# Two-layer transformer trunk: feed-forward, attention and feed-forward with RMS normalisation

A Trainium2 kernel in raw Bass, and a series of changes to it. Each change is traced through the code, then its result is given.

sync streams 112 weight chunks from DRAM into the two slots of `raw`, each as a front part of 2048 columns and a back part of 1024. Each part is split into a rounded copy `whi`, made mostly by scalar, and a remainder `wlo`, subtracted by vector or gpsimd; tensor forms a weight product from three terms, high by high, high by low and low by high, accumulated in PSUM. Each of the `DEPTH` = 2 layers runs `ffn`, `mix` and `ffn`, with `norm` scaling the input of each stage and vector adding results into `X`. Chunk 0 is special: its front arrives in three loads counted by `lead_in`, and `lead` consumes it while vector splits the lower half and gpsimd the upper. Counting semaphores order everything: `hi_front` and `w_front` count one per front half, and `reload` overwrites a slot only after `w_front` and `w_back` show that it has been split.

## The inputs

The reference program's inputs, by name, type and shape:

~~~text
x: float32 [1, 256, 1024]
ffn1_norm: float32 [2, 1024]
ffn1_gate: float32 [2, 1024, 2816]
ffn1_up: float32 [2, 1024, 2816]
ffn1_down: float32 [2, 2816, 1024]
mix_norm: float32 [2, 1024]
w_in: float32 [2, 1024, 2768]
b_forget: float32 [2, 8]
ckv_norm: float32 [2, 128]
w_uk: float32 [2, 128, 8, 64]
w_uv: float32 [2, 128, 8, 64]
w_out: float32 [2, 1024, 1024]
ffn2_norm: float32 [2, 1024]
ffn2_gate: float32 [2, 1024, 2816]
ffn2_up: float32 [2, 1024, 2816]
ffn2_down: float32 [2, 2816, 1024]
rel_bias: float32 [32, 8]
final_norm: float32 [1024]
~~~

## The kernel

This version passes the check below. Parts that the changes do not touch are left out, as marked.

~~~python
from contextlib import ExitStack
import numpy as np
import concourse.bass as bass
from concourse import mybir
F32 = mybir.dt.float32
F32R = mybir.dt.float32r
BF16 = mybir.dt.bfloat16
ALU = mybir.AluOpType
ACT = mybir.ActivationFunctionType
P = 128
D = 1024
S = 256
S3 = 3 * P
DEPTH = 2
NB = S // P
KT = D // P
HD = 64
NH = 8
TOPK = S // 4
DFF = ((8 * D // 3 + P - 1) // P) * P
NF = DFF // P
NBUCKET = 32
MAXDIST = 128
EPS = 1e-6
NEG = -1e30
TAKEN = -3e38
LOWEST = -3.4e38
SCALE = HD ** -0.5
W_SCALE = NH ** -0.5
UNIT = 1024
FRONT = 2 * UNIT
CHUNK = 3 * UNIT
MIXC = 12
LC = 2 * NF + MIXC
NCHUNK = DEPTH * LC
TAB = 384
TINY = 8
KW = HD + 2 * NH
MIX_USED = [(KT * (P + KW), TINY), (FRONT, UNIT), (FRONT, UNIT), (FRONT, UNIT), (FRONT, UNIT), (FRONT, UNIT),
            (FRONT, TINY), (FRONT, UNIT), (UNIT, TINY), (FRONT, UNIT), (FRONT, UNIT), (UNIT, UNIT)]
NEXT = [(MIX_USED[0], MIX_USED[1][0]), ((FRONT, UNIT), FRONT)] * (DEPTH - 1) + [(MIX_USED[0], MIX_USED[1][0]), ((0, 0), 0)]
KI, QI, KA, QA, FX = 0, 1, 5, 9, 13
NFEAT = 21
NQI = KA - QI
NWIDE = 8
NTILE = 1 + NFEAT - QA - NWIDE
G_FFN1, G_MIX, G_FFN2, G_CKV, G_BF = 0, KT, 2 * KT, 3 * KT, 3 * KT + 1
NG = G_BF + NH
C_ID = 0
C_GN = C_ID + P
C_CM = C_GN + DEPTH * NG
C_NC = C_CM + S
C_U = C_NC + S3
NC = C_U + NB * S
C_OH = NC
def trunk(nc, x, stream, final_gain, consts, rel_bias, out, table):
    with ExitStack() as ctx:
        def sb(name, shape, dt=F32):
            return ctx.enter_context(nc.sbuf_tensor(name, shape, dt))
        def sems(names):
            return [ctx.enter_context(nc.semaphore(n)) for n in names.split()]
# ... lines 62 to 64 left out
        X = sb("X", [P, NB, D])
# ... lines 66 to 127 left out
        tri = cst[:, C_U:C_U + NB * S].rearrange("p (b t) -> p b t", b=NB)
        onehot = decay[0:NBUCKET, 0, :]
        rb = decay[0:NBUCKET, 1, 0:NH]
        onehot_r = ohi[0:NBUCKET, 0:2, :].rearrange("p a t -> p (a t)")[:, 0:TAB]
        rbhi, rblo = (olo[0:NBUCKET, 0, i * NH:(i + 1) * NH] for i in range(2))
        tab = prT[0:NH, 0, :]
        ps = ctx.enter_context(nc.psum_tensor("ps", [P, 8, 512], F32))
        GU = 4
        ROWS_FFN, ROWS_MIX = 2, 7
        CB = 2
        KIB = 0
        TABB = 3
        WARMB = 3
        WFB = 3
        SUM = 1
        LOGB, TURNB, PVB, FILLB, VALB = 6, 5, 4, 2, 0
        NPAIR = NH
        TILEB = 5, 4, 3, 2
        tlo = [t[:, i, :] for t in (ur, ht) for i in range(2)]
        tsum = [val[:, i // 2, D // 2 + i % 2 * S:D // 2 + (i % 2 + 1) * S] for i in range(4)]
        front_in, back_in = sems("front_in0 front_in1"), sems("back_in0 back_in1")
        lead_in, x_in = sems("lead_in0 lead_in1 lead_in2"), sems("x_in0 x_in1")
        lead_hi, id_in = sems("lead_hi id_in")
        table_in, const_in, rb_in, fgain_in = sems("table_in const_in rb_in fgain_in")
        table_out, bias_in, out_done = sems("table_out bias_in out_done")
        half_set, nident_set, rb_set, tab_mm, tab_sb = sems(
            "half_set nident_set rb_set tab_mm tab_sb")
        hi_front, hi_back = sems("hi_front hi_back")
# ... lines 156 to 178 left out
        def chunk(l, k, i=0):
            return l * LC + i * 2 + k
        def arrivals(l, k, i=0):
            return (l * (LC // 2) + i + (k // 2 + 1)) * 16
        def front_arrivals(l, k, i=0):
            return arrivals(l, k, i) if k % 2 else (l * (LC // 2) + i + k // 2) * 16
        block = ctx.enter_context(nc.Block())
        @block.sync
        def _(sp):
            sp.dma_start(X[:, 0, :], x[:, 0, :]).then_inc(x_in[0], 16)
            sp.dma_start(X[:, 1, :], x[:, 1, :]).then_inc(x_in[1], 16)
            for g, at in ((0, slice(0, 512)), (1, slice(512, UNIT)), (2, slice(UNIT, FRONT))):
                sp.dma_start(raw[:, 0, at], stream[0, :, at]).then_inc(lead_in[g], 16)
            def load_front(s, i):
                sp.dma_start(raw[:, s, 0:FRONT], stream[bass.ds(i * 2 + s, 1), :, 0:FRONT].rearrange(
                    "a p n -> (a p) n")).then_inc(front_in[s], 16)
            def load_back(s, i):
                sp.dma_start(raw[:, s, FRONT:CHUNK], stream[bass.ds(i * 2 + s, 1), :, FRONT:CHUNK].rearrange(
                    "a p n -> (a p) n")).then_inc(back_in[s], 16)
            def reload(i):
                for s in range(2):
                    sp.wait_ge(w_front, (i * 2 + s - 1) * 2)
                    load_front(s, i)
                    sp.wait_ge(w_back, i * 2 + s - 1)
                    load_back(s, i)
            load_front(1, 0)
            load_back(0, 0)
            load_back(1, 0)
            sp.dma_start(cst[:, C_CM:NC], consts[:, C_CM:NC]).then_inc(const_in, 16)
            reload(1)
            with sp.Fori(2, NCHUNK // 2) as i:
                reload(i)
            sp.wait_ge(fin_act, 1)
            sp.wait_ge(fin_out, 1)
            sp.dma_start(out[0, :, :], xn[:, 0, :]).then_inc(out_done, 16)
            sp.wait_ge(fin_out, 2)
            sp.dma_start(out[1, :, 0:512], xn[:, 1, 0:512]).then_inc(out_done, 16)
            sp.wait_ge(out_done, 16 * 3)
        @block.gpsimd
        def _(pool):
            nc.gpsimd.memset(mone[:], -1.0)
            nc.gpsimd.memset(mhalf[:], -0.5).then_inc(half_set, 1)
            pool.wait_ge(half_set, 1)
            def power(n):
                for b in range(NB):
                    pool.wait_ge(ms_out, n * NB + b + 1)
                    nc.gpsimd.tensor_tensor(rstd[:, b:b + 1], ms[:, b:b + 1], mhalf[:, b:b + 1],
                                            ALU.pow).then_inc(rstd_out, 1)
            def split_front(l, m, half):
                k = NF + m
                s, at = k % 2, slice(half * UNIT, (half + 1) * UNIT)
                pool.wait_ge(w_front, chunk(l, k) * 2 + half)
                pool.wait_ge(hi_front, chunk(l, k) * 2 + (half + 1))
                nc.gpsimd.tensor_tensor(wlo[:, s, at], raw[:, s, at], whi[:, s, at].bitcast(F32),
                                        ALU.subtract).then_inc(w_front, 1)
            def split_back(l, m):
                k = NF + m
                s, at = k % 2, slice(FRONT, CHUNK)
                pool.wait_ge(w_back, chunk(l, k))
                pool.wait_ge(hi_back, chunk(l, k) + 1)
                nc.gpsimd.tensor_tensor(wlo[:, s, at], raw[:, s, at], whi[:, s, at].bitcast(F32),
                                        ALU.subtract).then_inc(w_back, 1)
            def scale(l, t0, t1):
                for t in range(t0, t1):
                    pool.wait_ge(tsum_out, l * NWIDE + (t + 1))
                    nc.gpsimd.tensor_tensor(feat[:, QA + t, :], tsum[t % 4], rows[:, :], ALU.mult).then_inc(scaled_out, 1)
            def share(l, hh):
                n, s = l * 2 * NH + hh + 1, hh % 4
                pool.wait_ge(pr_out, n)
                nc.gpsimd.tensor_tensor(rinv[:, :, hh], rsum[:, :, hh], mone[:, :], ALU.pow).then_inc(rinv_out, 1)
                pool.wait_ge(rinv_out, n)
                for b, at, m in ((0, slice(0, P), P), (1, slice(P, S3), S)):
                    t = nc.gpsimd.tensor_tensor(pr[:, s, at], pr[:, s, at], rinv[:, b, hh:hh + 1].to_broadcast([P, m]),
                                                ALU.mult)
                t.then_inc(prn_out, 1)
            pool.wait_ge(rb_in, 16)
            pool.wait_ge(table_in, 16)
            nc.gpsimd.tensor_copy(rbhi, rb).then_inc(rb_set, 1)
            nc.gpsimd.tensor_copy(onehot_r, onehot).then_inc(rb_set, 1)
            pool.wait_ge(rb_set, 2)
            nc.gpsimd.tensor_tensor(rblo, rb, rbhi.bitcast(F32), ALU.subtract).then_inc(rb_set, 1)
            up = slice(UNIT, FRONT)
            pool.wait_ge(lead_in[2], 16)
            nc.gpsimd.tensor_copy(whi[:, 0, up], raw[:, 0, up]).then_inc(hi_front, 2)
            pool.wait_ge(hi_front, 2)
            pool.wait_ge(w_front, 1)
            nc.gpsimd.tensor_tensor(wlo[:, 0, up], raw[:, 0, up], whi[:, 0, up].bitcast(F32), ALU.subtract
                                    ).then_inc(w_front, 1)
            LAST = DEPTH * 3
            for l in range(DEPTH):
                power(l * 3)
                power(l * 3 + 1)
                pool.wait_ge(cms_out, l + 1)
                nc.gpsimd.tensor_tensor(crstd[:, :], cms[:, :], mhalf[:, :], ALU.pow).then_inc(crstd_out, 1)
                split_front(l, 4, 0)
                scale(l, 0, 1)
# ... lines 275 to 282 left out
                for hh in range(2 * NH):
                    share(l, hh)
                    if hh == 1:
                        pool.wait_ge(decay_in, (l + 1) * 16)
                        pool.wait_ge(const_in, 16)
                    if hh in (1, 3):
                        nc.gpsimd.tensor_tensor(decay[:, :, (hh - 1) * P:hh * P], decay[:, :, hh // 2 * P + P:hh // 2 * P + S],
                                                cmask[:, P:S].unsqueeze(1).to_broadcast([P, NH, P]), ALU.add
                                                ).then_inc(decay_set, 1)
                power(l * 3 + 2)
            pool.wait_ge(fgain_in, 16)
            pool.wait_ge(x_ready, LAST * 2 * NB + 2)
            nc.gpsimd.tensor_tensor(xg[0], X[:, 0, 512:D], fgain[:, 512:D], ALU.mult).then_inc(xg_out[0], 1)
            power(LAST)
        @block.scalar
        def _(act):
            def split_front(l, k, i=0, used=FRONT):
                act.wait_ge(front_in[k % 2], front_arrivals(l, k, i))
                for at in (slice(0, used // 2), slice(used // 2, used)):
                    nc.scalar.copy(whi[:, k % 2, at], raw[:, k % 2, at]).then_inc(hi_front, 1)
            def split_back(l, k, i=0, used=UNIT):
                act.wait_ge(back_in[k % 2], arrivals(l, k, i))
                nc.scalar.copy(whi[:, k % 2, FRONT:FRONT + used],
                               raw[:, k % 2, FRONT:FRONT + used]).then_inc(hi_back, 1)
            def squares(n, b):
                act.wait_ge(x_ready, n * (2 * NB) + (2 * b + 2))
                nc.scalar.activation(xn[:, b, :], X[:, b, :], ACT.Square,
                                     accum_out=ss[:, b:b + 1]).then_inc(ss_out, 1)
            def norm(n, g, l, first=False):
                squares(n, 0)
                if first:
                    act.wait_ge(id_in, 16)
                for k in range(KT):
                    if k % 2 == 0:
                        act.wait_ge(xt_mm, n * (KT // 2) + (k // 2 + 1))
                    nc.scalar.mul(xhi[:, k, :], ps[:, 4 + k // 2, S * (k % 2):S * (k % 2) + S],
                                  gains_all[:, l, g + k:g + k + 1]).then_inc(xhi_out, 1)
                squares(n, 1)
                if first:
                    act.wait_ge(hi_front, 2)
                    split_front(l, 1)
            def ffn(l, phase):
                k0 = phase * (NF + MIXC)
                def step(f, i=0, back=UNIT, front=FRONT):
                    s, n = f % 2, l * (2 * NF) + i * 2 + (phase * NF + f)
                    bank = GU + 2 * s
                    if f > 0:
                        act.wait_ge(gate_mm, n + 1)
                        nc.scalar.copy(glo[:, s, :], ps[:, bank, S:2 * S]).then_inc(glo_out, 1)
                    act.wait_ge(hg_out, n + 1)
                    nc.scalar.activation(sig[:, s, :], hg[:, s, :], ACT.Sigmoid).then_inc(sig_out, 1)
                    if 0 < f < NF - 1:
                        act.wait_ge(front_done, n + 1)
                        nc.scalar.copy(ulo[:, s, :], ps[:, bank + 1, S:2 * S]).then_inc(ulo_out, 1)
                    act.wait_ge(h_out, n + 1)
                    nc.scalar.copy(hhi[:, s, :], hf[:, s, :]).then_inc(hhi_out, 1)
                    if back:
                        if f > 0:
                            act.wait_ge(back_done, n)
                        split_back(l, k0 + f + 1, i, back)
                    if front:
                        act.wait_ge(front_done, n + 1)
                        split_front(l, k0 + f + 2, i, front)
                if (l, phase) == (0, 0):
                    act.wait_ge(tab_mm, 1)
                    nc.scalar.mul(tab, ps[0:NH, TABB, 0:TAB], 1.0 / SCALE).then_inc(tab_sb, 1)
                    act.wait_ge(tab_sb, 1)
                    act.dma_start(table[:, 0:TAB], tab).then_inc(table_out, 16)
                step(0)
                step(1)
                with act.Fori(0, NF // 2 - 2) as i:
                    step(2, i)
                    step(3, i)
                if (l, phase) == (0, 0):
                    act.wait_ge(table_out, 16)
                    act.dma_start(table[:, TAB:P * TAB].rearrange("h (p y) -> h p y", y=TAB),
                                  table[:, 0:TAB].unsqueeze(1).to_broadcast([NH, P - 1, TAB])).then_inc(table_out, 16)
                (front, back), after = NEXT[l * 2 + phase]
                step(NF - 2, front=front)
                step(NF - 1, back=back, front=after)
            def mix(l):
                def front(m):
                    split_front(l, NF + m, used=MIX_USED[m][0] if m < MIXC else FRONT)
                def back(m):
                    split_back(l, NF + m, used=MIX_USED[m][1] if m < MIXC else UNIT)
# ... lines 368 to 376 left out
                def out_high(p):
                    act.wait_ge(pv_mm, l * NPAIR + p + 1)
                    nc.scalar.copy(ohi[:, p, :], ps[:, PVB, 0:S]).then_inc(othi_out, 1)
                def query_out(j):
                    act.wait_ge(feat_mm, l * NFEAT + j + 1)
                    nc.scalar.copy(feat[:, j, :], ps[:, GU + j % 2, 0:S]).then_inc(qi_out, 1)
                if l == 0:
                    act.wait_ge(table_out, 32)
                    skew = table[:, P - 1:P - 1 + P * (TAB - 1)].rearrange("h (p y) -> p h y", y=TAB - 1)
                    act.dma_start(bias[:, :, :], skew[:, :, 0:S]).then_inc(bias_in, 16)
                    act.dma_start(fgain[:, :], final_gain).then_inc(fgain_in, 16)
                back(1)
                act.wait_ge(ct_out, l + 1)
                nc.scalar.activation(csq, ct, ACT.Square).then_inc(csq_out, 1)
                query_out(QI)
                act.wait_ge(c_mm, l + 1)
                front(2)
                act.wait_ge(az_out, l + 1)
                nc.scalar.activation(ez[:], az[:], ACT.Exp, scale=-1.0).then_inc(ez_out, 1)
                act.wait_ge(ez_out, l + 1)
                nc.scalar.activation(lz[:], ez[:], ACT.Ln, bias=1.0).then_inc(lz_out, 1)
                act.wait_ge(feat_mm, l * NFEAT + (KI + 1))
                back(2)
                query_out(QI + 1)
                act.wait_ge(cum_mm, l + 1)
                nc.scalar.mul(ncum, ps[0:NH, SUM, 0:S], -1.0 / SCALE).then_inc(ncum_out, 1)
                act.wait_ge(ncum_out, l + 1)
                act.wait_ge(bias_in, 16)
# ... lines 405 to 416 left out
                def key_out(j):
                    act.wait_ge(feat_mm, l * NFEAT + j + 1)
                    nc.scalar.copy(feat[:, j, :], ps[:, GU + j % 2, 0:S]).then_inc(ka_out, 1)
                def tile_low(t):
                    act.wait_ge(feat_mm, l * NFEAT + (QA + t + 1))
                    nc.scalar.copy(tlo[t % 4], ps[:, TILEB[t % 4], S:2 * S]).then_inc(tlo_out, 1)
                relu_head(0)
                relu_head(1)
# ... lines 425 to 507 left out
            for b in range(NB):
                for j in range(2):
                    at = slice(j * 512, (j + 1) * 512)
                    act.wait_ge(x_ready, n * 2 * NB + (2 * b + j + 1))
                    nc.scalar.activation(xn[:, b, at], X[:, b, at], ACT.Square, accum_out=ssh[:, b, j:j + 1]).then_inc(ss_out, 1)
            for b in range(NB):
                act.wait_ge(xg_out[b], 1)
                act.wait_ge(rstd_out, n * NB + b + 1)
                nc.scalar.mul(xn[:, b, 512:D], xg[b], rstd[:, b:b + 1]).then_inc(fin_act, 1)
            act.wait_ge(fin_act, 2)
            act.dma_start(out[1, :, 512:D], xn[:, 1, 512:D]).then_inc(out_done, 16)
        @block.tensor
        def _(pe):
            def three(out_, a, b, start, stop):
                nc.tensor.matmul(out_, a[0], b[0], start=start, stop=False)
                nc.tensor.matmul(out_, a[0], b[1], start=False, stop=False)
                return nc.tensor.matmul(out_, a[1], b[0], start=False, stop=stop)
            def wide(bank, a, k):
                nc.tensor.matmul(ps[:, bank, :], a[0], xboth[:, k, :], start=k == 0, stop=False)
                return nc.tensor.matmul(ps[:, bank, 0:S], a[1], xhi[:, k, :], start=False, stop=k == KT - 1)
            def first(pairs, n):
                for k in range(KT):
                    pe.wait_ge(xhi_out, n + k + 1)
# ... lines 531 to 538 left out
            def idle(n):
                for _ in range(n):
                    nc.tensor.matmul(ps[:, WARMB, 0:S], chi[:, 0:P], chi[:, :], start=True, stop=True)
            def lead(n):
                def lead_w(part, g, k):
                    return part[:, 0, g * UNIT + k * P:g * UNIT + (k + 1) * P]
                def gate_low(k):
                    nc.tensor.matmul(ps[:, 0, 0:S], lead_w(wlo, 0, k), xhi[:, k, :], start=False, stop=False)
                for k in range(KT):
                    if k % 4 == 0:
                        pe.wait_ge(lead_hi, k // 4 + 1)
                    pe.wait_ge(xhi_out, n + k + 1)
                    nc.tensor.matmul(ps[:, 0, 0:S], lead_w(whi, 0, k), xhi[:, k, :], start=k == 0, stop=False)
                    if k < KT // 2:
                        idle(1)
                    elif k < KT - 1:
                        pe.wait_ge(w_front, 1)
                        gate_low(2 * k - KT)
                        gate_low(2 * k - KT + 1)
                gate_low(KT - 2)
                gate_low(KT - 1)
                pe.wait_ge(hi_front, 2)
                for k in range(KT):
                    nc.tensor.matmul(ps[:, 1, 0:S], lead_w(whi, 1, k), xhi[:, k, :], start=k == 0, stop=False)
                for k in range(KT):
                    pe.wait_ge(xlo_out, n + k + 1)
                    if k == KT - 2:
                        pe.wait_ge(w_front, 2)
                        for m in range(KT):
                            nc.tensor.matmul(ps[:, 1, 0:S], lead_w(wlo, 1, m), xhi[:, m, :], start=False, stop=False)
                    last = [nc.tensor.matmul(ps[:, g, 0:S], lead_w(whi, g, k), xlo[:, k, :], start=False, stop=k == KT - 1)
                            for g in range(2)]
                return last
            def relative_bias():
                pe.wait_ge(rb_set, 3)
                nc.tensor.matmul(ps[0:NH, TABB, 0:TAB], rbhi, onehot_r, start=True, stop=False)
                nc.tensor.matmul(ps[0:NH, TABB, 0:TAB], rblo, onehot_r, start=False, stop=True).then_inc(tab_mm, 1)
            def w(s, at, n):
                return whi[:, s, at:at + n], wlo[:, s, at:at + n]
            def xt(k, b=None):
                at = slice(0, S) if b is None else slice(b * P, (b + 1) * P)
                return xhi[:, k, at], xlo[:, k, at]
            def front_here(l, k, i=0, half=1):
                pe.wait_ge(w_front, chunk(l, k, i) * 2 + (half + 1))
            def back_here(l, k, i=0):
                pe.wait_ge(w_back, chunk(l, k, i) + 1)
# ... lines 585 to 595 left out
            def spread(bank):
                for b in range(NB):
                    t = nc.tensor.matmul(ps[:, bank, b * P:(b + 1) * P], ones[:, :], diag[:, b, :], start=True, stop=True)
                return t
            def spread_rows(n, bank):
                pe.wait_ge(diag_out, n + 1)
                spread(bank).then_inc(rows_mm, 1)
            def ffn(l, phase):
                k0 = phase * (NF + MIXC)
                def up(f, i=0):
# ... lines 606 to 660 left out
            def mix(l):
                def front(m, half=1):
                    front_here(l, NF + m, 0, half)
                    return m % 2
                def back(m):
                    back_here(l, NF + m)
                    return m % 2
                def tile(j, s, at, midway=None, bank=GU):
                    if QI + 2 <= j < QA:
                        pe.wait_ge(qi_out, l * NQI + (j - 2))
                    elif j >= QA + NWIDE + 2:
                        pe.wait_ge(feat_out, l * NTILE + (j - QA - NWIDE))
                    elif j >= QA + NWIDE:
                        pe.wait_ge(tsum_out, l * NWIDE + (j - QA - 1))
                    for k in range(KT):
                        if midway and k == KT // 2:
                            midway()
                        t = three(ps[:, bank + j % 2, 0:S], w(s, at + k * P, P), xt(k), k == 0, k == KT - 1)
                    t.then_inc(feat_mm, 1)
# ... lines 680 to 689 left out
                def value(u, b, s, at):
                    for kk in range(2):
                        t = three(ps[:, VALB + b, :], xt(2 * u + kk, b), w(s, at + kk * 512, 512),
                                  2 * u + kk == 0, 2 * u + kk == KT - 1)
                    t.then_inc(vf_mm, 1)
                def project(k, b, s, at):
                    a = ohi[:, k, b * P:(b + 1) * P], olo[:, k, b * P:(b + 1) * P]
                    for j in range(2):
                        t = three(ps[:, 2 * b + j, :], a, w(s, at + j * 512, 512), k == 0, k == KT - 1)
                        if k == KT - 1 and j == 0:
                            t.then_inc(acc_mm, 1)
                    t.then_inc(wo_mm, 1)
                def logits(p):
                    g, h2 = divmod(p, NH // 2)
                    q, key = (QA + h2, KA + h2) if g == 0 else (FX + 2 * h2, FX + 2 * h2 + 1)
                    if p:
                        pe.wait_ge(lg_out, l * 2 * NH + 2 * p)
                    if g and h2 < 2:
                        pe.wait_ge(scaled_out, l * NWIDE + (6 + 2 * h2))
                    elif g:
                        pe.wait_ge(feat_out, l * NTILE + (2 * h2 - 1))
                    for i in range(2):
                        if g == 0:
                            nc.tensor.matmul(ps[:, LOGB + i, 0:S3], nident[:], drop[:], start=True, stop=True)
                    for i in range(2):
                        rows = slice(HD * i, HD * i + HD)
                        nc.tensor.matmul(ps[:, LOGB + i, 0:P], feat[rows, q, 0:P], feat[rows, key, 0:P],
                                         start=g == 1, stop=True, skip_group_check=True)
                    for i in range(2):
                        rows = slice(HD * i, HD * i + HD)
                        nc.tensor.matmul(ps[:, LOGB + i, P:S3], feat[rows, q, P:S], feat[rows, key, :],
                                         start=g == 1, stop=True, skip_group_check=True).then_inc(qk_mm, 1)
                def turn(hh):
                    pe.wait_ge(prn_out, l * 2 * NH + (hh + 1))
                    if hh:
                        pe.wait_ge(prT_out, l * 2 * NH + hh)
                    for j in range(3):
                        t = nc.tensor.transpose(ps[:, TURNB, j * P:(j + 1) * P], pr[:, hh % 4, j * P:(j + 1) * P], ident)
                    t.then_inc(tr_mm, 1)
                def attend(p):
                    pe.wait_ge(prT_out, l * 2 * NH + (2 * p + 2))
                    if p:
                        pe.wait_ge(otlo_out, l * NPAIR + p)
                    if p == NH // 2:
                        pe.wait_ge(vf_out, l * NB + NB)
                    for i in range(2):
                        v = slice((2 * p + i) * HD, (2 * p + i + 1) * HD)
                        nc.tensor.matmul(ps[i * HD:(i + 1) * HD, PVB, 0:S], val[:, 0, v], prT[:, i, 0:S],
                                         start=True, stop=False)
                    for i in range(2):
                        v = slice((2 * p + i) * HD, (2 * p + i + 1) * HD)
                        t = nc.tensor.matmul(ps[i * HD:(i + 1) * HD, PVB, P:S], val[:, 1, v], prT[:, i, S:S3],
                                             start=False, stop=True)
                    t.then_inc(pv_mm, 1)
# ... lines 744 to 754 left out
                def latent_rows():
                    pe.wait_ge(cdiag_out, l + 1)
                    spread(CB).then_inc(crows_mm, 1)
                s = front(0)
                t, u = first([(ps[:, CB, 0:S], lambda k: w(0, k * P, P)),
                              (ps[0:KW, KIB, 0:S], lambda k: w(0, KT * P + k * KW, KW))], l * (3 * KT) + KT)
                t.then_inc(c_mm, 1)
                u.then_inc(feat_mm, 1)
                tile(QI, front(1, 0), 0, lambda: spread_rows(l * 3 + 1, ROWS_MIX))
                tile(QI + 1, front(1), UNIT, token_major)
                tile(QI + 2, back(1), FRONT, latent_rows)
                pe.wait_ge(logf_out, l + 1)
                for b in range(NB):
                    t = nc.tensor.matmul(ps[0:NH, SUM, b * P:S], logf[:, b, :], tri[:, b, b * P:S], start=b == 0, stop=b == 1)
                t.then_inc(cum_mm, 1)
                s = front(2)
                tile(QI + 3, s, 0)
                def index(h2, bank):
                    pe.wait_ge(qi_out, l * NQI + (h2 + 1))
                    if h2 >= 2:
# ... lines 775 to 826 left out
                logits(1)
                tile(FX + 6, front(6, 0), 0, bank=FILLB)
                turn(0)
                tile(FX + 7, front(6), UNIT, bank=FILLB)
                turn(1)
                logits(2)
                attend(0)
                s = front(7)
                value(0, 0, s, 0)
                value(0, 1, s, 0)
                turn(2)
                value(1, 0, s, UNIT)
                turn(3)
                logits(3)
                attend(1)
                value(1, 1, s, UNIT)
                back(7)
                value(2, 0, s, FRONT)
                turn(4)
                value(2, 1, s, FRONT)
                turn(5)
                logits(4)
                attend(2)
                s = front(8)
                value(3, 0, s, 0)
                turn(6)
                value(3, 1, s, 0)
                turn(7)
                logits(5)
                attend(3)
                s = front(9)
                pe.wait_ge(otlo_out, l * NPAIR + 1)
                pe.wait_ge(vf_out, l * NB + NB)
                project(0, 0, s, 0)
                project(0, 1, s, 0)
                turn(8)
                pe.wait_ge(otlo_out, l * NPAIR + 2)
                project(1, 0, s, UNIT)
                turn(9)
                logits(6)
                attend(4)
                project(1, 1, s, UNIT)
                back(9)
                pe.wait_ge(otlo_out, l * NPAIR + 3)
                project(2, 0, s, FRONT)
                turn(10)
                project(2, 1, s, FRONT)
                turn(11)
                logits(7)
                attend(5)
                s = front(10)
                pe.wait_ge(otlo_out, l * NPAIR + 4)
                project(3, 0, s, 0)
                project(3, 1, s, 0)
                turn(12)
                pe.wait_ge(otlo_out, l * NPAIR + 5)
                project(4, 0, s, UNIT)
                turn(13)
                project(4, 1, s, UNIT)
                attend(6)
                back(10)
                pe.wait_ge(otlo_out, l * NPAIR + 6)
                project(5, 0, s, FRONT)
                turn(14)
                project(5, 1, s, FRONT)
                turn(15)
# ... lines 893 to 913 left out
        def _(dve):
            def split_front(l, k, i=0, used=FRONT, halves=(0, 1)):
                for half in halves:
                    s, at = k % 2, slice(half * (used // 2), (half + 1) * (used // 2))
                    dve.wait_ge(hi_front, chunk(l, k, i) * 2 + (half + 1))
                    nc.vector.tensor_tensor(wlo[:, s, at], raw[:, s, at], whi[:, s, at].bitcast(F32),
                                            ALU.subtract).then_inc(w_front, 1)
            def split_back(l, k, i=0, used=UNIT):
                s, at = k % 2, slice(FRONT, FRONT + used)
                dve.wait_ge(hi_back, chunk(l, k, i) + 1)
                nc.vector.tensor_tensor(wlo[:, s, at], raw[:, s, at], whi[:, s, at].bitcast(F32),
                                        ALU.subtract).then_inc(w_back, 1)
            def wait_apart(sem_, value, column=0):
                dve.wait_ge(sem_, value)
                nc.vector.memset(spare[:, column:column + 1], 0.0)
            def mean(n, b):
                dve.wait_ge(ss_out, n * NB + b + 1)
                nc.vector.tensor_scalar(ms[:, b:b + 1], ss[:, b:b + 1], 1.0 / D, EPS, ALU.mult, ALU.add
                                        ).then_inc(ms_out, 1)
            def norm(n, g, l, k, bank, first=False):
                if first:
                    for i in range(2):
                        at = slice(i * 512, (i + 1) * 512)
                        dve.wait_ge(lead_in[i], 16)
                        nc.vector.tensor_copy(whi[:, 0, at], raw[:, 0, at]).then_inc(lead_hi, 1)
                    dve.wait_ge(lead_hi, 2)
                    nc.vector.tensor_tensor(wlo[:, 0, 0:UNIT], raw[:, 0, 0:UNIT], whi[:, 0, 0:UNIT].bitcast(F32),
                                            ALU.subtract).then_inc(w_front, 1)
                for t in range(KT):
                    if t % 2 == 0:
                        dve.wait_ge(xhi_out, n * KT + (t + 2))
                    nc.vector.scalar_tensor_tensor(
                        out=xlo[:, t, :], in0=ps[:, 4 + t // 2, S * (t % 2):S * (t % 2) + S],
                        scalar=gains_all[:, l, g + t:g + t + 1], in1=xhi[:, t, :].bitcast(F32),
                        op0=ALU.mult, op1=ALU.subtract).then_inc(xlo_out, 1)
                mean(n, 0)
                if first:
                    mean(n, 1)
                    dve.wait_ge(w_front, 2)
                split_front(l, k, halves=(0,))
                if not first:
                    mean(n, 1)
                for b in range(NB):
                    dve.wait_ge(rstd_out, n * NB + b + 1)
                    t = nc.vector.tensor_scalar(diag[:, b, :], ident, rstd[:, b:b + 1], None, ALU.mult)
                t.then_inc(diag_out, 1)
                split_front(l, k, halves=(1,))
                if g == G_FFN1:
                    split_back(l, 0)
                dve.wait_ge(rows_mm, n + 1)
                nc.vector.tensor_copy(rows[:, :], ps[:, bank, 0:S]).then_inc(rows_out, 1)
                dve.wait_ge(rows_out, n + 1)
            def residual(b, j, factor):
                at = slice(j * 512, (j + 1) * 512)
                nc.vector.scalar_tensor_tensor(out=X[:, b, at], in0=ps[:, 2 * b + j, :], scalar=factor,
                                               in1=X[:, b, at], op0=ALU.mult, op1=ALU.add).then_inc(x_ready, 1)
            def ffn(l, phase):
                k0 = phase * (NF + MIXC)
                def step(f, i=0, back=UNIT, front=FRONT):
                    s, n = f % 2, l * (2 * NF) + i * 2 + (phase * NF + f)
                    dve.wait_ge(gate_mm, n + 1)
                    if f == 0:
                        nc.vector.tensor_tensor(hg[:, s, :], ps[:, 0, 0:S], rows[:, :], ALU.mult).then_inc(hg_out, 1)
                    else:
                        m, bank = l * (2 * NF - 2) + i * 2 + (phase * (NF - 1) + f), GU + 2 * s
                        dve.wait_ge(glo_out, m)
                        nc.vector.tensor_tensor(gsum[:, s, :], ps[:, bank, 0:S], glo[:, s, :], ALU.add).then_inc(gsum_out, 1)
                        dve.wait_ge(gsum_out, m)
                        nc.vector.tensor_tensor(hg[:, s, :], gsum[:, s, :], rows[:, :], ALU.mult).then_inc(hg_out, 1)
                    dve.wait_ge(hg_out, n + 1)
                    nc.vector.tensor_tensor(ur[:, s, :], hg[:, s, :], rows[:, :], ALU.mult).then_inc(ur_out, 1)
                    dve.wait_ge(sig_out, n + 1)
                    dve.wait_ge(ur_out, n + 1)
                    nc.vector.tensor_tensor(ht[:, s, :], ur[:, s, :], sig[:, s, :], ALU.mult).then_inc(ht_out, 1)
                    dve.wait_ge(front_done, n + 1)
                    if f in (0, NF - 1):
                        up = ps[:, 1 if f == 0 else GU + 2 * s + 1, 0:S]
                    else:
                        u = l * (2 * NF - 4) + i * 2 + (phase * (NF - 2) + f)
                        dve.wait_ge(ulo_out, u)
                        nc.vector.tensor_tensor(usum[:, s, :], ps[:, bank + 1, 0:S], ulo[:, s, :], ALU.add
                                                ).then_inc(usum_out, 1)
                        dve.wait_ge(usum_out, u)
                        up = usum[:, s, :]
                    dve.wait_ge(ht_out, n + 1)
                    nc.vector.tensor_tensor(hf[:, s, :], ht[:, s, :], up, ALU.mult).then_inc(h_out, 1)
                    dve.wait_ge(hhi_out, n + 1)
                    nc.vector.tensor_tensor(hlo[:, s, :], hf[:, s, :], hhi[:, s, :].bitcast(F32), ALU.subtract
                                            ).then_inc(hlo_out, 1)
                    if back:
                        split_back(l, k0 + f + 1, i, back)
                    if front:
                        split_front(l, k0 + f + 2, i, front)
                step(0)
                step(1)
                with dve.Fori(0, NF // 2 - 2) as i:
                    step(2, i)
                    step(3, i)
                (front, back), after = NEXT[l * 2 + phase]
                step(NF - 2, front=front)
                step(NF - 1, back=back if phase == 0 else 0, front=0)
                for b, j in ((0, 0), (0, 1), (1, 0)):
                    dve.wait_ge(acc_mm, l * 8 + 5 * phase + (2 * b + j + 1))
                    residual(b, j, 0.5)
                dve.wait_ge(back_done, l * (2 * NF) + (phase + 1) * NF)
                residual(1, 1, 0.5)
            def mix(l):
                def front(m, halves=(0, 1)):
                    split_front(l, NF + m, used=MIX_USED[m][0] if m < MIXC else FRONT, halves=halves)
                def back(m):
                    split_back(l, NF + m, used=MIX_USED[m][1] if m < MIXC else UNIT)
# ... lines 1025 to 1049 left out
                def turned(hh):
                    dve.wait_ge(tr_mm, l * 2 * NH + (hh + 1))
                    nc.vector.tensor_copy(prT[:, hh % 2, :], ps[:, TURNB, 0:S3]).then_inc(prT_out, 1)
                def out_low(p):
                    dve.wait_ge(othi_out, l * NPAIR + (p + 1))
                    nc.vector.tensor_tensor(olo[:, p, :], ps[:, PVB, 0:S], ohi[:, p, :].bitcast(F32), ALU.subtract
                                            ).then_inc(otlo_out, 1)
# ... lines 1057 to 1066 left out
                dve.wait_ge(const_in, 16)
                dve.wait_ge(c_mm, l + 1)
                nc.vector.tensor_tensor(ct, ps[:, CB, 0:S], rows[:, :], ALU.mult).then_inc(ct_out, 1)
                dve.wait_ge(feat_mm, l * NFEAT + KI + 1)
# ... lines 1071 to 1084 left out
                dve.wait_ge(z_out, l + 1)
                nc.vector.tensor_scalar(mz[:], zf[:], 0.0, None, ALU.min)
                nc.vector.scalar_tensor_tensor(out=az[:], in0=zf[:], scalar=-1.0, in1=zf[:], op0=ALU.mult,
                                               op1=ALU.max).then_inc(az_out, 1)
                dve.wait_ge(css_mm, l + 1)
                nc.vector.tensor_scalar(cms[:, :], ps[:, CB, 0:NB], 1.0 / P, EPS, ALU.mult, ALU.add).then_inc(cms_out, 1)
                front(2, (0,))
                dve.wait_ge(crstd_out, l + 1)
                for b in range(NB):
                    t = nc.vector.tensor_scalar(diag[:, b, :], ident, crstd[:, b:b + 1], None, ALU.mult)
                t.then_inc(cdiag_out, 1)
                dve.wait_ge(lz_out, l + 1)
                nc.vector.tensor_tensor(logf[:], mz[:], lz[:], ALU.subtract).then_inc(logf_out, 1)
                front(2, (1,))
                dve.wait_ge(crows_mm, l + 1)
                nc.vector.tensor_tensor(cn, ct, ps[:, CB, 0:S], ALU.mult).then_inc(cn_out, 1)
                back(2)
                dve.wait_ge(chi_out, l + 1)
                nc.vector.scalar_tensor_tensor(out=clo[:], in0=cn, scalar=gains_all[:, l, G_CKV:G_CKV + 1],
                                               in1=chi[:].bitcast(F32), op0=ALU.mult, op1=ALU.subtract
                                               ).then_inc(clo_out, 1)
                front(3)
                for h in range(NH):
# ... lines 1108 to 1134 left out
                tile_sum(6)
                dve.wait_ge(w_front, chunk(l, NF + 6) * 2)
                front(6, (0,))
                tile_sum(7)
# ... lines 1139 to 1204 left out
            def first_half(b):
                dve.wait_ge(ss_out, n * NB + 2 * b + 1)
                nc.vector.tensor_scalar(part[:, b:b + 1], ssh[:, b, 0:1], 1.0 / D, EPS, ALU.mult, ALU.add
                                        ).then_inc(part_out, 1)
# ... lines 1209 to 1244 left out
def by_k(w, n):
    layers, k, cols = w.shape
    return w.reshape(layers, k // P, P, cols // n, n).transpose(0, 3, 2, 1, 4).reshape(layers, cols // n, P, -1)
# ... lines 1248 to 1293 left out
def kernel(**inputs):
# ... lines 1295 to 1298 left out
    args = [nc.dram_tensor(k, v.shape, F32, kind="ExternalInput").ap() for k, v in arrays.items()]
    out = nc.dram_tensor("out", (NB, P, D), F32, kind="ExternalOutput").ap()
    table = nc.dram_tensor("table", (NH, P * TAB), F32, kind="Internal").ap()
# ... lines 1302 to 1305 left out
~~~

## The check

Each version is built for the chip and then run in the instruction-level simulator with its race detector on. The run must end, and the outputs must be finite and agree with the reference within bounds. A version can fail by a data race (a PSUM bank conflict among them), a semaphore race, a deadlock, NaN or inf, wrong values, a read of memory that it has not written, or a refusal by the build. The simulator fills memory that was never written with NaN and refuses most reads of bytes that still belong to an earlier tile.

## Change 1, to the kernel above

~~~diff
--- before.py
+++ after.py
@@ -549,20 +549,17 @@
                         pe.wait_ge(lead_hi, k // 4 + 1)
                     pe.wait_ge(xhi_out, n + k + 1)
                     nc.tensor.matmul(ps[:, 0, 0:S], lead_w(whi, 0, k), xhi[:, k, :], start=k == 0, stop=False)
-                    if k < KT // 2:
+                    if k < KT - 1:
                         idle(1)
-                    elif k < KT - 1:
-                        pe.wait_ge(w_front, 1)
-                        gate_low(2 * k - KT)
-                        gate_low(2 * k - KT + 1)
-                gate_low(KT - 2)
-                gate_low(KT - 1)
+                pe.wait_ge(w_front, 1)
+                for k in range(KT):
+                    nc.tensor.matmul(ps[:, 0, 0:S], lead_w(wlo, 0, k), xhi[:, k, :], start=False, stop=False)
                 pe.wait_ge(hi_front, 2)
                 for k in range(KT):
                     nc.tensor.matmul(ps[:, 1, 0:S], lead_w(whi, 1, k), xhi[:, k, :], start=k == 0, stop=False)
                 for k in range(KT):
                     pe.wait_ge(xlo_out, n + k + 1)
-                    if k == KT - 2:
+                    if k == KT // 2:
                         pe.wait_ge(w_front, 2)
                         for m in range(KT):
                             nc.tensor.matmul(ps[:, 1, 0:S], lead_w(wlo, 1, m), xhi[:, m, :], start=False, stop=False)
~~~

The change makes `lead` issue the first group's `wlo` products in one loop after the `whi` products, adds `idle` matmuls in their former place, and moves the second group's `wlo` products to `k == KT // 2`. Two things are to be checked: whether `w_front` can reach 2 without later progress by `lead`, and whether the added `idle` writes to bank `WARMB` touch no live data.

In the first `norm`, vector gives `w_front` its first increment with the subtract into `wlo[:, 0, 0:UNIT]`, ahead of its `xlo` loop. gpsimd gives the second with the subtract into `wlo[:, 0, up]`, after `lead_in[2]` at 16, its own `hi_front` at 2 and `w_front` at 1. `lead` gives none of its matmuls a `then_inc` and returns only the last two, so none of these waits can depend on how far `lead` has come. The moved wait follows five `xlo_out` counts, and vector issues all eight before its own wait for `w_front` at 2. The count reaches 2 with tensor parked there.

The idles rise from four to seven, all into `ps[:, WARMB, 0:S]`, bank 3. The four at k = 0 to 3 wrote those columns already, and between them and the new three `lead` writes only bank 0, so nothing can become live in bank 3. The Trainium skill's page "PSUM — Partial Sum Buffer" confines what a starting matmul clears to its own bank, so bank 0's sum survives. It still receives eight `wlo` products.

Verdict: it passes the check.

Result: the version passed the check.

## Change 2, on top of change 1

~~~diff
--- before.py
+++ after.py
@@ -131,6 +131,7 @@
         onehot_r = ohi[0:NBUCKET, 0:2, :].rearrange("p a t -> p (a t)")[:, 0:TAB]
         rbhi, rblo = (olo[0:NBUCKET, 0, i * NH:(i + 1) * NH] for i in range(2))
         tab = prT[0:NH, 0, :]
+        turned_at = [prT[:, i, :] for i in range(2)] + [t[:, :, :].rearrange("p a t -> p (a t)")[:, 0:S3] for t in (sig, hg)]
         ps = ctx.enter_context(nc.psum_tensor("ps", [P, 8, 512], F32))
         GU = 4
         ROWS_FFN, ROWS_MIX = 2, 7
@@ -317,9 +318,11 @@
                         act.wait_ge(xt_mm, n * (KT // 2) + (k // 2 + 1))
                     nc.scalar.mul(xhi[:, k, :], ps[:, 4 + k // 2, S * (k % 2):S * (k % 2) + S],
                                   gains_all[:, l, g + k:g + k + 1]).then_inc(xhi_out, 1)
+                if first:
+                    act.wait_ge(lead_in[2], 16)
+                    nc.scalar.copy(whi[:, 0, UNIT:FRONT], raw[:, 0, UNIT:FRONT]).then_inc(hi_front, 2)
                 squares(n, 1)
                 if first:
-                    act.wait_ge(hi_front, 2)
                     split_front(l, 1)
             def ffn(l, phase):
                 k0 = phase * (NF + MIXC)
@@ -389,12 +392,12 @@
                 act.wait_ge(ct_out, l + 1)
                 nc.scalar.activation(csq, ct, ACT.Square).then_inc(csq_out, 1)
                 query_out(QI)
-                act.wait_ge(c_mm, l + 1)
-                front(2)
                 act.wait_ge(az_out, l + 1)
                 nc.scalar.activation(ez[:], az[:], ACT.Exp, scale=-1.0).then_inc(ez_out, 1)
                 act.wait_ge(ez_out, l + 1)
                 nc.scalar.activation(lz[:], ez[:], ACT.Ln, bias=1.0).then_inc(lz_out, 1)
+                act.wait_ge(c_mm, l + 1)
+                front(2)
                 act.wait_ge(feat_mm, l * NFEAT + (KI + 1))
                 back(2)
                 query_out(QI + 1)
@@ -542,8 +545,6 @@
             def lead(n):
                 def lead_w(part, g, k):
                     return part[:, 0, g * UNIT + k * P:g * UNIT + (k + 1) * P]
-                def gate_low(k):
-                    nc.tensor.matmul(ps[:, 0, 0:S], lead_w(wlo, 0, k), xhi[:, k, :], start=False, stop=False)
                 for k in range(KT):
                     if k % 4 == 0:
                         pe.wait_ge(lead_hi, k // 4 + 1)
@@ -827,7 +828,6 @@
                 tile(FX + 7, front(6), UNIT, bank=FILLB)
                 turn(1)
                 logits(2)
-                attend(0)
                 s = front(7)
                 value(0, 0, s, 0)
                 value(0, 1, s, 0)
@@ -835,6 +835,7 @@
                 value(1, 0, s, UNIT)
                 turn(3)
                 logits(3)
+                attend(0)
                 attend(1)
                 value(1, 1, s, UNIT)
                 back(7)
@@ -843,13 +844,13 @@
                 value(2, 1, s, FRONT)
                 turn(5)
                 logits(4)
-                attend(2)
                 s = front(8)
                 value(3, 0, s, 0)
                 turn(6)
                 value(3, 1, s, 0)
                 turn(7)
                 logits(5)
+                attend(2)
                 attend(3)
                 s = front(9)
                 pe.wait_ge(otlo_out, l * NPAIR + 1)
@@ -861,7 +862,6 @@
                 project(1, 0, s, UNIT)
                 turn(9)
                 logits(6)
-                attend(4)
                 project(1, 1, s, UNIT)
                 back(9)
                 pe.wait_ge(otlo_out, l * NPAIR + 3)
@@ -870,17 +870,19 @@
                 project(2, 1, s, FRONT)
                 turn(11)
                 logits(7)
+                attend(4)
                 attend(5)
                 s = front(10)
                 pe.wait_ge(otlo_out, l * NPAIR + 4)
                 project(3, 0, s, 0)
+                turn(12)
                 project(3, 1, s, 0)
-                turn(12)
+                turn(13)
                 pe.wait_ge(otlo_out, l * NPAIR + 5)
                 project(4, 0, s, UNIT)
-                turn(13)
+                turn(14)
                 project(4, 1, s, UNIT)
-                attend(6)
+                turn(15)
                 back(10)
                 pe.wait_ge(otlo_out, l * NPAIR + 6)
                 project(5, 0, s, FRONT)
@@ -943,10 +945,11 @@
                         out=xlo[:, t, :], in0=ps[:, 4 + t // 2, S * (t % 2):S * (t % 2) + S],
                         scalar=gains_all[:, l, g + t:g + t + 1], in1=xhi[:, t, :].bitcast(F32),
                         op0=ALU.mult, op1=ALU.subtract).then_inc(xlo_out, 1)
+                    if first and t == KT // 2 - 1:
+                        split_front(l, 0, halves=(1,))
                 mean(n, 0)
                 if first:
                     mean(n, 1)
-                    dve.wait_ge(w_front, 2)
                 split_front(l, k, halves=(0,))
                 if not first:
                     mean(n, 1)
@@ -955,7 +958,7 @@
                     t = nc.vector.tensor_scalar(diag[:, b, :], ident, rstd[:, b:b + 1], None, ALU.mult)
                 t.then_inc(diag_out, 1)
                 split_front(l, k, halves=(1,))
-                if g == G_FFN1:
+                if first:
                     split_back(l, 0)
                 dve.wait_ge(rows_mm, n + 1)
                 nc.vector.tensor_copy(rows[:, :], ps[:, bank, 0:S]).then_inc(rows_out, 1)
@@ -1008,7 +1011,7 @@
                     step(3, i)
                 (front, back), after = NEXT[l * 2 + phase]
                 step(NF - 2, front=front)
-                step(NF - 1, back=back if phase == 0 else 0, front=0)
+                step(NF - 1, back=back, front=0)
                 for b, j in ((0, 0), (0, 1), (1, 0)):
                     dve.wait_ge(acc_mm, l * 8 + 5 * phase + (2 * b + j + 1))
                     residual(b, j, 0.5)
@@ -1085,16 +1088,16 @@
                                                op1=ALU.max).then_inc(az_out, 1)
                 dve.wait_ge(css_mm, l + 1)
                 nc.vector.tensor_scalar(cms[:, :], ps[:, CB, 0:NB], 1.0 / P, EPS, ALU.mult, ALU.add).then_inc(cms_out, 1)
-                front(2, (0,))
                 dve.wait_ge(crstd_out, l + 1)
                 for b in range(NB):
                     t = nc.vector.tensor_scalar(diag[:, b, :], ident, crstd[:, b:b + 1], None, ALU.mult)
                 t.then_inc(cdiag_out, 1)
                 dve.wait_ge(lz_out, l + 1)
                 nc.vector.tensor_tensor(logf[:], mz[:], lz[:], ALU.subtract).then_inc(logf_out, 1)
-                front(2, (1,))
                 dve.wait_ge(crows_mm, l + 1)
                 nc.vector.tensor_tensor(cn, ct, ps[:, CB, 0:S], ALU.mult).then_inc(cn_out, 1)
+                front(2, (0,))
+                front(2, (1,))
                 back(2)
                 dve.wait_ge(chi_out, l + 1)
                 nc.vector.scalar_tensor_tensor(out=clo[:], in0=cn, scalar=gains_all[:, l, G_CKV:G_CKV + 1],
~~~

The change adds the chunk 0 upper-half split to the scalar and vector streams, defers `front(2)`, defines `turned_at`, and reorders `turn` and `attend` calls, dropping `attend(6)` and repeating `turn(14)` and `turn(15)`. Two things are to be checked: whether `hi_front` and `w_front` advance exactly once per half of chunk 0 across all engines, and whether `prT` holds a pair's own transposes whenever `attend` reads it.

Chunk 0 should add 2 to `hi_front`. gpsimd keeps `nc.gpsimd.tensor_copy(whi[:, 0, up], raw[:, 0, up]).then_inc(hi_front, 2)`, and scalar now issues `nc.scalar.copy(whi[:, 0, UNIT:FRONT], raw[:, 0, UNIT:FRONT]).then_inc(hi_front, 2)`, which makes 4. Both wait for `lead_in[2]`; the diff removes `act.wait_ge(hi_front, 2)`, which had put scalar behind gpsimd's copy. The Trainium skill's page "Trainium Architecture — The Big Picture" says engines synchronize only through semaphores. Two unordered engines write the same 1024 columns of `whi`: a data race.

`w_front` gets 3: vector's lower half, gpsimd's upper half and vector's new `split_front(l, 0, halves=(1,))`. Those two upper subtracts are unordered too and collide in `wlo`, a second data race.

`turned` still writes `prT[:, hh % 2, :]`, and `turned_at` has no user. With `turn(2)` and `turn(3)` ahead of `attend(0)`, tensor's `turn(3)` waits for `prT_out` from `turned(2)`, which vector issues only after `out_low(0)`, and that needs `attend(0)`. That fault lies in `mix`, after chunk 0's copies.

Verdict: it fails with a data race.

Result: the version failed with a data race.

~~~text
RaceCondition: Single-core race (core 0)
WRITE(whi) without proper synchronization with prior op WRITE(whi) which is Pool instruction #11, but this WRITE is only synchronized with Pool instructions through #6.
Prior Instruction I-128 :  PL TensorCopy out=[dt.float32r@whi_set+1024:[[6144, 128], [1, 1024]]] in=[dt.float32@raw_set+1024:[[6144, 128], [1, 1024]]]  update:S[hi_front]+=2
Current Instruction I-420 : ACT TensorCopy out=[dt.float32r@whi_set+1024:[[6144, 128], [1, 1024]]] in=[dt.float32@raw_set+1024:[[6144, 128], [1, 1024]]]  update:S[hi_front]+=2
~~~

## Change 3, on top of change 1

This one passes the check and is taken as given; a later change starts from it.

~~~diff
--- before.py
+++ after.py
@@ -209,11 +209,11 @@
             with sp.Fori(2, NCHUNK // 2) as i:
                 reload(i)
             sp.wait_ge(fin_act, 1)
-            sp.wait_ge(fin_out, 1)
-            sp.dma_start(out[0, :, :], xn[:, 0, :]).then_inc(out_done, 16)
-            sp.wait_ge(fin_out, 2)
-            sp.dma_start(out[1, :, 0:512], xn[:, 1, 0:512]).then_inc(out_done, 16)
-            sp.wait_ge(out_done, 16 * 3)
+            sp.dma_start(out[0, :, 512:D], xn[:, 0, 512:D]).then_inc(out_done, 16)
+            for b in range(NB):
+                sp.wait_ge(fin_out, b + 1)
+                sp.dma_start(out[b, :, 0:512], xn[:, b, 0:512]).then_inc(out_done, 16)
+            sp.wait_ge(out_done, 16 * NB * 2)
         @block.gpsimd
         def _(pool):
             nc.gpsimd.memset(mone[:], -1.0)
@@ -257,13 +257,6 @@
             nc.gpsimd.tensor_copy(onehot_r, onehot).then_inc(rb_set, 1)
             pool.wait_ge(rb_set, 2)
             nc.gpsimd.tensor_tensor(rblo, rb, rbhi.bitcast(F32), ALU.subtract).then_inc(rb_set, 1)
-            up = slice(UNIT, FRONT)
-            pool.wait_ge(lead_in[2], 16)
-            nc.gpsimd.tensor_copy(whi[:, 0, up], raw[:, 0, up]).then_inc(hi_front, 2)
-            pool.wait_ge(hi_front, 2)
-            pool.wait_ge(w_front, 1)
-            nc.gpsimd.tensor_tensor(wlo[:, 0, up], raw[:, 0, up], whi[:, 0, up].bitcast(F32), ALU.subtract
-                                    ).then_inc(w_front, 1)
             LAST = DEPTH * 3
             for l in range(DEPTH):
                 power(l * 3)
@@ -317,9 +310,11 @@
                         act.wait_ge(xt_mm, n * (KT // 2) + (k // 2 + 1))
                     nc.scalar.mul(xhi[:, k, :], ps[:, 4 + k // 2, S * (k % 2):S * (k % 2) + S],
                                   gains_all[:, l, g + k:g + k + 1]).then_inc(xhi_out, 1)
+                if first:
+                    act.wait_ge(lead_in[2], 16)
+                    nc.scalar.copy(whi[:, 0, UNIT:FRONT], raw[:, 0, UNIT:FRONT]).then_inc(hi_front, 2)
                 squares(n, 1)
                 if first:
-                    act.wait_ge(hi_front, 2)
                     split_front(l, 1)
             def ffn(l, phase):
                 k0 = phase * (NF + MIXC)
@@ -389,12 +384,12 @@
                 act.wait_ge(ct_out, l + 1)
                 nc.scalar.activation(csq, ct, ACT.Square).then_inc(csq_out, 1)
                 query_out(QI)
-                act.wait_ge(c_mm, l + 1)
-                front(2)
                 act.wait_ge(az_out, l + 1)
                 nc.scalar.activation(ez[:], az[:], ACT.Exp, scale=-1.0).then_inc(ez_out, 1)
                 act.wait_ge(ez_out, l + 1)
                 nc.scalar.activation(lz[:], ez[:], ACT.Ln, bias=1.0).then_inc(lz_out, 1)
+                act.wait_ge(c_mm, l + 1)
+                front(2)
                 act.wait_ge(feat_mm, l * NFEAT + (KI + 1))
                 back(2)
                 query_out(QI + 1)
@@ -762,7 +757,7 @@
                 tile(QI + 2, back(1), FRONT, latent_rows)
                 pe.wait_ge(logf_out, l + 1)
                 for b in range(NB):
-                    t = nc.tensor.matmul(ps[0:NH, SUM, b * P:S], logf[:, b, :], tri[:, b, b * P:S], start=b == 0, stop=b == 1)
+                    t = nc.tensor.matmul(ps[0:NH, SUM, 0:S], logf[:, b, :], tri[:, b, :], start=b == 0, stop=b == 1)
                 t.then_inc(cum_mm, 1)
                 s = front(2)
                 tile(QI + 3, s, 0)
@@ -943,10 +938,11 @@
                         out=xlo[:, t, :], in0=ps[:, 4 + t // 2, S * (t % 2):S * (t % 2) + S],
                         scalar=gains_all[:, l, g + t:g + t + 1], in1=xhi[:, t, :].bitcast(F32),
                         op0=ALU.mult, op1=ALU.subtract).then_inc(xlo_out, 1)
+                    if first and t == KT // 2 - 1:
+                        split_front(l, 0, halves=(1,))
                 mean(n, 0)
                 if first:
                     mean(n, 1)
-                    dve.wait_ge(w_front, 2)
                 split_front(l, k, halves=(0,))
                 if not first:
                     mean(n, 1)
@@ -955,7 +951,7 @@
                     t = nc.vector.tensor_scalar(diag[:, b, :], ident, rstd[:, b:b + 1], None, ALU.mult)
                 t.then_inc(diag_out, 1)
                 split_front(l, k, halves=(1,))
-                if g == G_FFN1:
+                if first:
                     split_back(l, 0)
                 dve.wait_ge(rows_mm, n + 1)
                 nc.vector.tensor_copy(rows[:, :], ps[:, bank, 0:S]).then_inc(rows_out, 1)
@@ -1008,7 +1004,7 @@
                     step(3, i)
                 (front, back), after = NEXT[l * 2 + phase]
                 step(NF - 2, front=front)
-                step(NF - 1, back=back if phase == 0 else 0, front=0)
+                step(NF - 1, back=back, front=0)
                 for b, j in ((0, 0), (0, 1), (1, 0)):
                     dve.wait_ge(acc_mm, l * 8 + 5 * phase + (2 * b + j + 1))
                     residual(b, j, 0.5)
@@ -1085,16 +1081,16 @@
                                                op1=ALU.max).then_inc(az_out, 1)
                 dve.wait_ge(css_mm, l + 1)
                 nc.vector.tensor_scalar(cms[:, :], ps[:, CB, 0:NB], 1.0 / P, EPS, ALU.mult, ALU.add).then_inc(cms_out, 1)
-                front(2, (0,))
                 dve.wait_ge(crstd_out, l + 1)
                 for b in range(NB):
                     t = nc.vector.tensor_scalar(diag[:, b, :], ident, crstd[:, b:b + 1], None, ALU.mult)
                 t.then_inc(cdiag_out, 1)
                 dve.wait_ge(lz_out, l + 1)
                 nc.vector.tensor_tensor(logf[:], mz[:], lz[:], ALU.subtract).then_inc(logf_out, 1)
-                front(2, (1,))
                 dve.wait_ge(crows_mm, l + 1)
                 nc.vector.tensor_tensor(cn, ct, ps[:, CB, 0:S], ALU.mult).then_inc(cn_out, 1)
+                front(2, (0,))
+                front(2, (1,))
                 back(2)
                 dve.wait_ge(chi_out, l + 1)
                 nc.vector.scalar_tensor_tensor(out=clo[:], in0=cn, scalar=gains_all[:, l, G_CKV:G_CKV + 1],
~~~

## Change 4, to the kernel above

~~~diff
--- before.py
+++ after.py
@@ -949,7 +949,6 @@
                 mean(n, 0)
                 if first:
                     mean(n, 1)
-                    dve.wait_ge(w_front, 2)
                 split_front(l, k, halves=(0,))
                 if not first:
                     mean(n, 1)
~~~

The change removes vector's wait for `w_front` to reach 2 before it splits the first half of chunk 1 in the first `norm`. Two things are to be checked: whether `w_front` at 2 still implies that gpsimd's subtract into `wlo[:, 0, up]` is finished, and whether `reload` overwrites `raw[:, 0, up]` only after gpsimd has read it.

In the first `norm` vector's subtract into `wlo[:, 0, 0:UNIT]` brings `w_front` to 1, and gpsimd's subtract into `wlo[:, 0, up]` adds another. Vector's next increment is `split_front(l, k, halves=(0,))` for chunk 1, which waits for `hi_front` at 3. gpsimd's copy gives two of those counts and scalar's first half of chunk 1 the third, after `act.wait_ge(hi_front, 2)`. This places vector behind gpsimd's copy and not behind gpsimd's subtract. Only the deleted line did that, so the step from 1 to 2 can now come from either engine, and 2 no longer implies that gpsimd has finished.

`reload(1)` with s = 0 waits for `w_front` at (1 * 2 + 0 - 1) * 2 = 2, then issues `load_front(0, 1)` into `raw[:, 0, 0:FRONT]`. That range contains `raw[:, 0, up]`, which gpsimd's subtract reads. The order vector, vector, sync lets the load overwrite columns that gpsimd is still reading. It is a semaphore race at sync's wait, and a chip can lose data by it.

Verdict: it fails with a semaphore race.

Result: the version failed with a semaphore race.

~~~text
SemaphoreRace: DVE (I-4704) increments semaphore 125:w_front from 2 to 3 and is not ordered after SP (I-62)'s wait for it >= 2, which can be met by Pool (I-131) (incremented it to 2) and also by this update: on hardware the wait may pass after either.
~~~

## Change 5, on top of change 3

~~~diff
--- before.py
+++ after.py
@@ -537,8 +537,6 @@
             def lead(n):
                 def lead_w(part, g, k):
                     return part[:, 0, g * UNIT + k * P:g * UNIT + (k + 1) * P]
-                def gate_low(k):
-                    nc.tensor.matmul(ps[:, 0, 0:S], lead_w(wlo, 0, k), xhi[:, k, :], start=False, stop=False)
                 for k in range(KT):
                     if k % 4 == 0:
                         pe.wait_ge(lead_hi, k // 4 + 1)
@@ -926,7 +924,7 @@
                 if first:
                     for i in range(2):
                         at = slice(i * 512, (i + 1) * 512)
-                        dve.wait_ge(lead_in[i], 16)
+                        dve.wait_ge(lead_in[0], (i + 1) * 16)
                         nc.vector.tensor_copy(whi[:, 0, at], raw[:, 0, at]).then_inc(lead_hi, 1)
                     dve.wait_ge(lead_hi, 2)
                     nc.vector.tensor_tensor(wlo[:, 0, 0:UNIT], raw[:, 0, 0:UNIT], whi[:, 0, 0:UNIT].bitcast(F32),
~~~

The change deletes `gate_low` and makes vector's two lead copies wait on `lead_in[0]` for 16 and then 32, instead of on `lead_in[0]` and `lead_in[1]`. Two things are to be checked: whether the increments given to `lead_in[0]` total 32, and whether `raw[:, 0, 512:UNIT]` has landed when the second copy into `whi` starts.

sync's loop over `((0, slice(0, 512)), (1, slice(512, UNIT)), (2, slice(UNIT, FRONT)))` adds 16 to `lead_in[g]`, once for each g. `lead_in[0]` therefore ends at 16. Vector's `dve.wait_ge(lead_in[0], (i + 1) * 16)` asks for 16 at i = 0, which is met, and for 32 at i = 1, which is 16 more than it ever receives.

The load of `raw[:, 0, 512:UNIT]` does land, but it raises `lead_in[1]`, for which vector no longer waits. The second copy into `whi` never starts, and `lead_hi` stays at 1.

From there each engine stops. tensor, in `lead` at k = 4, waits for `lead_hi` at 2. Vector's first subtract sits behind its own wait, so `w_front` stays 0 while sync in `reload(1)` waits for 2. `mean(n, 0)` is not reached, so gpsimd's first `power` waits for `ms_out` at 1. scalar cannot pass `step(0)`, which needs `hg_out` from vector. No engine has an increment of `lead_in[0]` left to issue: a deadlock. The deleted `gate_low` had no caller.

Verdict: it deadlocks.

Result: the version deadlocked.

~~~text
DeadlockException: Deadlock detected!
simulate(): machine quiescent with 23 timeline(s) still parked — deadlock:
  core 0 I-129: parked on SemWait { wait: SyncWait { sync_type: semaphore, id: 131, ant_name: Some("ms_out"), wait_mode: sem_ge_imm, wait_value: Some(1), wait_reg: None }, receive_overhead_ns: 35 }
  core 0 I-131: parked on DeviceAcquire { device: Engine { engine: Pool, component: WAIT_STAGE }, role: OTHER, parts: DeviceParts { mask: 65535, mode: 0 } }
  core 0 I-133: parked on DeviceAcquire { device: Engine { engine: Pool, component: WAIT_STAGE }, role: OTHER, parts: DeviceParts { mask: 65535, mode: 0 } }
  core 0 I-135: parked on DeviceAcquire { device: Engine { engine: Pool, component: WAIT_STAGE }, role: OTHER, parts: DeviceParts { mask: 65535, mode: 0 } }
[cut]
~~~
